# A change to a kernel

A Trainium2 kernel in raw Bass. Each change is traced through the code before it is run; then its result is given, and at the end why.

## The inputs

From the reference program:

~~~python
D_MODEL = 1024
BATCH = 1
SEQ = 512
DEPTH = 1
MEM_LEN = 256
ATTN_HEADS = 16
ATTN_KV_HEADS = 4
HEAD_DIM = 64
WINDOW = 128
BLOCK = 128
SSD_EXPAND = 2
D_INNER = SSD_EXPAND * D_MODEL
SSD_HEAD_DIM = 64
SSD_HEADS = D_INNER // SSD_HEAD_DIM
SSD_GROUPS = 8
D_STATE = 128
CONV_K = 5
CHUNK = 128
X_HEADS = 4
X_HEAD_DIM = 128
D_FF = 4 * D_MODEL
EPS = 1e-6
Q_W = ATTN_HEADS * HEAD_DIM
KV_W = ATTN_KV_HEADS * HEAD_DIM
BC_W = SSD_GROUPS * D_STATE
XBC_W = D_INNER + 2 * BC_W
DT_W = 2 * SSD_HEADS
GATE_W = 2 * D_MODEL
OFF_K = Q_W
OFF_V = OFF_K + KV_W
OFF_Z = OFF_V + KV_W
OFF_XBC = OFF_Z + D_INNER
OFF_DT = OFF_XBC + XBC_W
OFF_GATE = OFF_DT + DT_W
D_IN_PROJ = OFF_GATE + GATE_W
CHUNK_2 = 64
ROPE_THETA = 10000.0
A_HEADS = 8
A_DK = 64
A_DV = 64
CONV_K_2 = 4
B_HEADS = 8
B_KV_HEADS = 2
B_HD = 64
IDX_HEADS = 8
IDX_HD = 64
TOPK_MAX = 256
N_GROUPS = 4
EXPERTS_PER_GROUP = 4
N_EXPERTS = N_GROUPS * EXPERTS_PER_GROUP
TOPK_IN_GROUP = 2
D_EXPERT = 256
A_QK_W = A_HEADS * A_DK
def setup_inputs(seed=0):
    out = dict(first_inputs(seed))
    for name, value in second_inputs(seed + 1).items():
        if name != "x":
            out[name + "_2"] = value
    return out
def setup_inputs(seed=0):
    import zlib
    import numpy as np
    out = dict(_drawn_inputs(seed))
    spreads = {}
    factors = {'attn_sink': 7.432,
     'conv_b': 2.708,
     'd_skip': 3.666,
     'norm_cross': 5.583,
     'norm_mem': 5.48,
     'b_gate_2': 5.098,
     'a_norm_g_2': 3.445,
     'b_router_group_2': 27.217,
     'b_router_expert_2': 12.046,
     'final_norm_g_2': 8.0,
     'norm_ffn': 3.907,
     'norm2_g_2': 3.138}
    for name, (base, spread) in spreads.items():
        noise = np.random.default_rng([zlib.crc32(name.encode()), seed]).standard_normal(out[name].shape)
        drawn = base * np.exp(spread * noise) if base else spread * noise
        out[name] = jnp.asarray(drawn.astype(out[name].dtype))
    for name, factor in factors.items():
        out[name] = (out[name] * factor).astype(out[name].dtype)
    return out
~~~

## The kernel

This version passes the check below. Parts that the changes do not touch are left out, as marked.

~~~python
from contextlib import ExitStack
import numpy as np
import concourse.bass as bass
from concourse import mybir
ALU = mybir.AluOpType
ACT = mybir.ActivationFunctionType
F32 = mybir.dt.float32
I32 = mybir.dt.int32
F32R = mybir.dt.float32r
AX = mybir.AxisListType
P = 128
T = 512
NT = T // P
D = 1024
DC = D // P
BANK = 512
EPS = 1e-6
# ... lines 18 to 35 left out
BH, BKV = 8, 2
# ... lines 37 to 39 left out
EXPERTS, EG, DE = 16, 4, 256
# ... lines 41 to 56 left out
class Core:
    def __init__(self, nc, ctx):
        self.nc, self.ctx = nc, ctx
        self.ps = ctx.enter_context(nc.psum_tensor("ps", [P, 8, BANK], F32))
        self.ring = ctx.enter_context(nc.sbuf_tensor("ring", [P, 2, 4096], F32))
# ... lines 62 to 101 left out
        for at in (hi_at, lo_at):
# ... lines 103 to 114 left out
    def take(self, *shape):
        n = int(np.prod(shape))
        assert self.top + n <= self.arena_size, (self.top, n)
        v = self.arena[:, self.top:self.top + n]
        self.top += n
        if len(shape) == 2:
            v = v.rearrange("p (a b) -> p a b", a=shape[0])
        elif len(shape) == 3:
            v = v.rearrange("p (a b c) -> p a b c", a=shape[0], b=shape[1])
        elif len(shape) == 4:
            v = v.rearrange("p (a b c d) -> p a b c d", a=shape[0], b=shape[1], c=shape[2])
        return v
# ... lines 127 to 150 left out
class Signal:
    def __init__(self, sem, base):
        self.sem, self.base = sem, base
    def at(self, n):
        return self.sem, self.base + n
class Beside:
    def __init__(self, steps, costs=None, at=None, **engines):
        self.steps, self.engines, self.at = steps, engines, at
# ... lines 159 to 171 left out
class Project:
    SLOT = 2048
    RAW = 4
    def __init__(self, core, jobs, repeat=1, start=None, params=None, lead=None, beside=None, between_loads=None,
                 banks=4, rests="dve"):
        self.BANKS, self.rests = banks, rests
        self.core, self.repeat, self.pair, self.start = core, repeat, core.weights, start
# ... lines 179 to 183 left out
        count = {"act": 0, "dve": 0}
# ... lines 185 to 205 left out
        self.count, self.chunks, self.follows = count, chunks, follows
# ... lines 207 to 231 left out
    def raw(self, k):
        par = k % self.RAW
        half = self.core.ring[:, par // 2, :]
        return half[:, (par % 2) * self.SLOT:(par % 2 + 1) * self.SLOT]
    def sync(self, sp):
        core = self.core
# ... lines 238 to 270 left out
        core, n = self.core, self.width(k)
# ... lines 272 to 274 left out
    def split_lo(self, eng, k, r):
        core, n = self.core, self.width(k)
        eng.wait_ge(core.hi_made, self.slot0 + k + 1 + r * self.n)
        eng.tensor_tensor(self.pair.lo[:, self.home(k), 0:n], self.raw(k)[:, 0:n],
                          self.pair.hi[:, self.home(k), 0:n].bitcast(F32), ALU.subtract).then_inc(core.split, 1)
    def wait_needs(self, eng, step, r):
        if step["needs"]:
            for e, c in step["needs"].items():
                if c:
                    eng.wait_ge(self.core.unit_stored[e], self.stored0[e] + c + r * self.count[e])
# ... lines 285 to 314 left out
    def source_lo(self, dve, k, r):
        if k < self.n and self.plan[k]["source"]:
            step = self.plan[k]
            j = step["j"]
            for c in range(j.kc):
                dve.wait_ge(self.core.pair_hi, self.chunk0 + step["chunks"] + c + 1 + r * self.chunks)
                dve.tensor_tensor(j.act.lo[:, c, 0:j.nt], j.source[:, c, 0:j.nt],
                                  j.act.hi[:, c, 0:j.nt].bitcast(F32), ALU.subtract).then_inc(self.core.pair_made, 1)
    def multiply(self, pe, k, r):
        core, nc = self.core, self.core.nc
# ... lines 325 to 331 left out
        for u in range(j.per_slot):
            m = first + u
            bank = m % self.BANKS
            if m >= self.BANKS or self.repeat > 1:
                e, c, f, _ = self.units[m - self.BANKS]
# ... lines 337 to 339 left out
                pe.wait_ge(core.unit_stored[e], self.stored0[e] + c + r * self.count[e])
# ... lines 341 to 362 left out
    def put(self, eng, name, k, r):
        core, step = self.core, self.plan[k]
        j, i, first = step["j"], step["i"], step["first"]
        for u in range(j.per_slot):
            m = first + u
            self.aside(name, eng, self.pieces_before(k, u + 1))
            if j.on == name:
                eng.wait_ge(core.unit_ready, self.unit0 + m + 1 + r * len(self.units))
                if j.with_last:
                    e, c = self.units[m - j.per_slot][:2]
                    eng.wait_ge(core.unit_stored[e], self.stored0[e] + c + r * self.count[e])
# ... lines 374 to 444 left out
def columns_of(w, kc, width, base=0, row0=0):
    view = w.rearrange("(k p) n -> p k n", p=P)
    return lambda i, r: view[:, row0:row0 + kc, base + i * width:base + (i + 1) * width]
class NormedPair:
    def __init__(self, core, src, gain, root, whole, pair, may_write):
        self.core, self.src, self.gain, self.root, self.whole, self.pair = core, src, gain, root, whole, pair
# ... lines 451 to 462 left out
    def vector(self, dve, c):
# ... lines 464 to 466 left out
        if 1 <= c <= DC:
            dve.wait_ge(self.core.pair_hi, self.chunk0 + c)
            dve.tensor_tensor(self.pair.lo[:, c - 1, :], self.whole[:, c - 1, :], self.pair.hi[:, c - 1, :].bitcast(F32),
                              ALU.subtract).then_inc(self.core.pair_made, 1)
class TokenScale:
    def __init__(self, core, src, sq, scale, diag, small):
        self.core, self.src, self.sq, self.scale, self.diag, self.small = core, src, sq, scale, diag, small
        self.n_squares, self.n_summed, self.n_var, self.n_root = core.norm_counts(DC + 1, 2, 2, 1)
    def scalar(self, act):
        squares, summed, var_ready, root_ready = self.core.norm_sems
        v, r, a = self.small
        for c in range(DC):
            act.activation(self.sq[:, c, :], self.src[:, c, :], ACT.Square).then_inc(squares, 1)
        act.wait_ge(var_ready, self.n_var + 1)
        act.activation(r, v, ACT.Sqrt).then_inc(root_ready, 1)
    def tensor(self, pe, step):
        core = self.core
# ... lines 484 to 494 left out
    def vector(self, dve):
        core = self.core
# ... lines 497 to 507 left out
        dve.tensor_scalar(v, core.ps[:, 4, 0:NT], 1.0 / D, EPS, ALU.mult, ALU.add).then_inc(var_ready, 1)
# ... lines 509 to 515 left out
class TokenScaleOfTwo:
    def __init__(self, core, src, sq, moving, scale, diag, one, both, small):
        self.core, self.src, self.sq, self.moving, self.scale, self.diag = core, src, sq, moving, scale, diag
        self.one, self.both, self.small = one, both, small
        self.n_squares, self.n_summed, self.n_var, self.n_root = core.norm_counts(DC, 2, 3, 2)
    def scalar(self, act):
        squares, summed, var_ready, root_ready = self.core.norm_sems
        v, r, a = self.small
        for c in range(DC):
            act.activation(self.sq[:, c, :], self.src[:, c, :], ACT.Square).then_inc(squares, 1)
        for n, root in enumerate((self.one, r)):
            act.wait_ge(var_ready, self.n_var + n + 1)
            act.activation(root, v, ACT.Sqrt).then_inc(root_ready, 1)
    def tensor(self, pe, step):
        core = self.core
# ... lines 531 to 543 left out
    def vector(self, dve):
        core = self.core
# ... lines 546 to 549 left out
        dve.tensor_scalar(v, sums[:, :, 0], 1.0 / D, EPS, ALU.mult, ALU.add).then_inc(var_ready, 1)
# ... lines 551 to 556 left out
        dve.tensor_scalar(v, a, EPS, None, ALU.add).then_inc(var_ready, 1)
# ... lines 558 to 577 left out
def mixer_kernel(nc, IN, out, debug):
    with ExitStack() as ctx:
        core = Core(nc, ctx)
        ps = core.ps
        sem = core.semaphore
        core.norm_sems = [core.semaphore(n) for n in ("squares_ready", "squares_summed", "variance_ready", "root_ready")]
        core.scaled, core.scaled_count = core.semaphore("norm_scaled"), 0
# ... lines 585 to 588 left out
        core.ident = core.take(P)
        core.ones = core.take(P)
        LE, GT, LT, GE = (core.take(P) for _ in range(4))
# ... lines 592 to 595 left out
        pieces, at = [], 0
        for name, n in (("norm_mix", 8), ("norm_cross", 8), ("norm_mem", 8), ("norm_ffn", 8), ("norm_final", 8),
                        ("ssd_norm", 16), ("conv_b", 32), ("conv_w", 160), ("norm1_g_2", 8), ("norm2_g_2", 8),
                        ("b_gate_2", 16), ("conv_w_2", 48), ("final_norm_g_2", 8)):
            flat = IN[name]
            flat = {1: lambda a: a.rearrange("(r c) -> r c", c=P),
# ... lines 602 to 613 left out
        core.top = -(-core.top // 8) * 8
        x_at = core.top
        xT = core.take(DC, T)
# ... lines 617 to 624 left out
        def stage_load():
# ... lines 626 to 645 left out
            def vector(dve):
                dve.memset(rows, 0.0).then_inc(s_prow, 1)
                for c in range(DC // 2):
                    dve.wait_ge(s_turned, c + 1)
                    dve.tensor_copy(xT[:, c, :], ps[:, c, :]).then_inc(s_copied, 1)
# ... lines 651 to 672 left out
        def turn(src, dst, chunks, nt=T):
            base = turns[0]
# ... lines 675 to 680 left out
            def vector(dve):
                for c in range(chunks):
                    dve.wait_ge(s_turned_to, base + c + 1)
# ... lines 684 to 742 left out
        def softplus_vector(dve, part, x, scratch, ready, base):
# ... lines 744 to 748 left out
            elif part == 1:
                dve.wait_ge(ready[1], base + 1)
# ... lines 751 to 771 left out
        def stage_attention():
# ... lines 773 to 792 left out
            U = HEADS * NT
            top, shift, total, den = (core.take(U) for _ in range(4))
# ... lines 795 to 852 left out
            def park_x(sp):
                core.begin(sp, before)
                sp.dma_start(x_parked, xT).then_inc(s_x_parked, 16)
# ... lines 856 to 972 left out
            def scalar(act, u):
                if u == 31:
                    act.wait_ge(softplus_sems[0], 1)
                    act.activation(soft[0], soft[0], ACT.Exp).then_inc(softplus_sems[1], 1)
                if 4 <= u < U + 4:
# ... lines 978 to 983 left out
                    act.activation(pr[:, n % PR, 0:w + 1], s[:, n % S, 0:w + 1], ACT.Exp, bias=shift[:, n:n + 1],
                                   accum_out=total[:, n:n + 1]).then_inc(probs_ready, 1)
# ... lines 986 to 1040 left out
        def softplus(x, u, a, b, ready, base, act_too):
# ... lines 1042 to 1045 left out
            def scalar(act):
                act.wait_ge(r0, base + 1)
                act.activation(u, u, ACT.Exp).then_inc(r1, 1)
            return vector, scalar
        expert_signals, router_signals = [], []
        def stages_ssd(attnT, gate_a):
# ... lines 1052 to 1092 left out
            def decay_vector(dve, step):
# ... lines 1094 to 1107 left out
                if step == 4:
# ... lines 1109 to 1120 left out
                    dve.tensor_tensor(rounded[turn_lo][0:2 * H, :], rounded[turn_lo][0:2 * H, :].bitcast(F32),
                                      rounded[turn_hi][0:2 * H, :].bitcast(F32), ALU.subtract).then_inc(s_a_ready, 1)
            def decay_scalar(act, step):
                if step == 0:
                    act.wait_ge(s_par, 48)
                    act.activation(alog, alog, ACT.Exp).then_inc(s_a, 1)
# ... lines 1127 to 1132 left out
                if step == 2:
                    act.wait_ge(s_sums, 1)
                    flat = lambda t: t.rearrange("p d c h -> p (d c h)")
                    act.activation(flat(into), ps[:, 4, 0:2 * NT * H], ACT.Exp)
                    act.activation(flat(whole), ps[:, 5, 0:2 * NT * H], ACT.Exp)
                    act.activation(flat(wst), ps[:, 6, 0:2 * NT * H], ACT.Exp).then_inc(s_exp, 1)
# ... lines 1139 to 1194 left out
            ss, vv, rr, aa = (core.take(NT) for _ in range(4))
# ... lines 1196 to 1198 left out
            later = dict(zip(
# ... lines 1200 to 1210 left out
            (w_landed0, w_landed1, u_ready, u_copied, z_ready, z_stored, conv_ready, feat_ready, turned,
             tok_ready, xw_ready, st_ready, prev_ready, cb_ready, cb_read, am_ready, diff_ready, ex_ready, m_ready,
             y_ready, y_read, y_done, ss_ready, v_ready, root_ready, y_final, y_turned, y_stored, diag_done, pads_zeroed) = (
                sem(f"ssd_{n}" + (f"_then_expert_{later[n]}" if n in later else "")) for n in (
# ... lines 1215 to 1222 left out
            w_hi, w_split = (sem(f"ssd_{n}_then_expert_{later[n]}") for n in ("weights_hi_made", "weights_split"))
# ... lines 1224 to 1312 left out
            def ssd_tensor(pe):
# ... lines 1314 to 1354 left out
                def front(g, turn_last):
                    for j in range(3):
# ... lines 1357 to 1362 left out
                        mm.then_inc(turned, 1)
# ... lines 1364 to 1415 left out
            def ssd_scalar(act):
                def weights_hi(g, n):
                    src, hi, _ = weights_of(n)
# ... lines 1419 to 1446 left out
                def to_tokens(g):
                    for j in range(3):
                        act.wait_ge(turned, g * 3 + (j + 1))
# ... lines 1450 to 1457 left out
                def decay(g, n):
# ... lines 1459 to 1461 left out
                    act.activation(ex[:, n // 2 % 2, n % 2, :], ps[:, SUMS[n % 2], :], ACT.Exp).then_inc(ex_ready, 1)
# ... lines 1463 to 1473 left out
                def square(g, c):
# ... lines 1475 to 1477 left out
                    act.activation(junk[:, c % 2, :], y[:, c, :], ACT.Square, accum_out=ss[:, c:c + 1]).then_inc(ss_ready, 1)
# ... lines 1479 to 1498 left out
                def root(g):
                    act.wait_ge(v_ready, g + 1)
                    act.activation(rr, vv, ACT.Sqrt).then_inc(root_ready, 1)
# ... lines 1502 to 1542 left out
            def ssd_vector(dve):
                def weights_lo(g, n):
                    src, hi, lo = weights_of(n)
                    dve.wait_ge(w_hi, g * 5 + (n + 1))
                    dve.tensor_tensor(lo, src, hi.bitcast(F32), ALU.subtract).then_inc(w_split, 1)
# ... lines 1548 to 1611 left out
                def norm(g):
                    dve.wait_ge(ss_ready, g * 4 + 4)
                    dve.tensor_scalar(vv, ss, 1.0 / GW, EPS, ALU.mult, ALU.add).then_inc(v_ready, 1)
# ... lines 1615 to 1663 left out
            def unpark(sp):
# ... lines 1665 to 1669 left out
                sp.dma_start(xT, x_parked).then_inc(s_unparked, 16)
# ... lines 1671 to 1693 left out
            flat = hT.rearrange("p c t -> p (c t)")
# ... lines 1695 to 1716 left out
            def mem_scalar(act, step):
                if step == 1:
                    act.wait_ge(s_turned_to, mem_turned + 4)
                    for b in range(4):
                        src = ps[:, 4 + b, :].rearrange("p (c t) -> p c t", c=2)
                        act.activation(memT[:, 2 * b:2 * b + 2, :], src, ACT.Copy)
                        act.activation(mem_sq[:, 2 * b:2 * b + 2, :], src, ACT.Square).then_inc(mem_squares, 1)
                if step == 3:
                    act.wait_ge(mem_var, n_var + 1)
                    act.activation(mem_r, mem_v, ACT.Sqrt).then_inc(mem_root, 1)
            def mem_vector(dve, step):
                if step == 3:
                    dve.wait_ge(mem_summed, n_summed + 1)
                    dve.tensor_scalar(mem_v, ps[:, 4, 0:MEM], 1.0 / D, EPS, ALU.mult, ALU.add).then_inc(mem_var, 1)
# ... lines 1731 to 1760 left out
        def stages_cross(memT):
# ... lines 1762 to 1768 left out
            U = X_HEADS * NT
            shift, total, den = (core.take(U) for _ in range(3))
# ... lines 1771 to 1841 left out
            def scalar(act):
                for u in range(U + 2):
                    if u < U:
# ... lines 1845 to 1847 left out
                        act.activation(pr[:, u % 3, :], ps[:, u % 3, 0:MEM], ACT.Exp, bias=shift[:, u:u + 1],
                                       accum_out=total[:, u:u + 1]).then_inc(probs_ready, 1)
# ... lines 1850 to 1901 left out
        def stages_second():
# ... lines 1903 to 1947 left out
            s_pos, s_inv, s_trig, s_fturned, s_copied2, s_padded = (
                sem(f"sparse_{n}") for n in ("positions_landed", "frequencies_made", "sines_ready", "turned", "copied",
# ... lines 1950 to 1957 left out
            def params(sp):
                core.begin(sp, before)
                sp.dma_start(x_parked, xT).then_inc(s_x_parked, 16)
# ... lines 1961 to 2036 left out
            def conv_vector(dve, n):
# ... lines 2038 to 2061 left out
                if n == 21:
                    dve.drain()
                    dve.tensor_scalar(v, v, EPS, None, ALU.add).then_inc(v_ready, 1)
# ... lines 2065 to 2074 left out
            def conv_scalar(act, n):
                if n == 0:
# ... lines 2077 to 2080 left out
                    act.activation(alog, alog, ACT.Exp).then_inc(s_a, 1)
# ... lines 2082 to 2100 left out
                if 17 <= n < 21:
# ... lines 2102 to 2104 left out
                    act.activation(squares[:, n - 17, :], tok[:, n - 17, 0:2 * AH * AD], ACT.Square).then_inc(sq_ready, 1)
                if n == 21:
                    act.wait_ge(v_ready, 1)
                    act.activation(norm_r[1], norm_r[0], ACT.Sqrt).then_inc(root_ready, 1)
# ... lines 2109 to 2164 left out
            tmp = core.take(2, 8 * 32)
# ... lines 2166 to 2184 left out
            shift, total, den = (core.take(NT, BH) for _ in range(3))
# ... lines 2186 to 2216 left out
            for place, t in enumerate(ORDER):
                table += [("score", t, h) for h in range(IH)]
                cost += [0.3] * IH
                waiting = [n for n, (of, _) in enumerate(batches) if of in ORDER[:place] and n >= probs]
# ... lines 2221 to 2480 left out
            base = r_at + 4 * T
# ... lines 2482 to 2484 left out
            U = core.take(2 * 4 * AD)
# ... lines 2486 to 2542 left out
            X, XT, NTr = ([[ring[:, 4 * i + 2 * par + h] for h in range(2)] for par in range(2)] for i in range(3))
# ... lines 2544 to 2556 left out
            (steps, sums, decays, prods, n_made, n_turned, nt_copied, lmasked, y_made, y_copied, z_made, x_up,
             uw_ready, uw_copied, ws_ready, v_made, out_made, state_up, qk_made, x_start, x_turned, xt_copied) = (
                sem(f"delta_{n}_") for n in names)
# ... lines 2560 to 2738 left out
            def delta_scalar(act):
                def decays_of(n):
# ... lines 2741 to 2743 left out
                    for d in range(2):
                        act.wait_ge(sums, 2 * n + d + 1)
                        act.activation(E[:, d, :], start_bank[d], ACT.Exp).then_inc(decays, 1)
# ... lines 2747 to 2791 left out
            def delta_vector(dve):
# ... lines 2793 to 2808 left out
                def start_x(c):
# ... lines 2810 to 2815 left out
                    for h in range(2):
                        dve.tensor_tensor(X[c % 2][h], over(core.ident), X[c % 2][h], ALU.subtract).then_inc(x_start, 1)
                def start_xt(c):
# ... lines 2819 to 2824 left out
                    for h in range(2):
                        dve.tensor_tensor(XT[c % 2][h], over(core.ident), XT[c % 2][h], ALU.subtract).then_inc(x_start, 1)
                def new_values(c):
                    dve.wait_ge(ws_ready, c + 1)
                    dve.tensor_tensor(V, U, scan_bank[0], ALU.subtract).then_inc(v_made, 1)
# ... lines 2830 to 2904 left out
            def out_scalar(act, step):
                if step == 0:
                    for t in range(NT):
                        act.activation(sqs[:, t, :], O[:, t, 0:512], ACT.Square).then_inc(osq, 1)
                if step == 1:
                    act.wait_ge(ov, 1)
                    act.activation(r, v, ACT.Sqrt).then_inc(oroot, 1)
# ... lines 2912 to 2918 left out
            def out_vector(dve, step):
                if step == 0:
# ... lines 2921 to 2926 left out
                    dve.tensor_scalar(v, v, 1.0 / AD, EPS, ALU.mult, ALU.add).then_inc(ov, 1)
# ... lines 2928 to 2961 left out
            def gates_and_stream(sp):
# ... lines 2963 to 2965 left out
                sp.dma_start(xT, x_parked).then_inc(s_unparked, 16)
# ... lines 2967 to 2997 left out
        def stages_moe():
            LG = EG + EXPERTS
            SPARE = TILES - EXPERTS
            x_tok = core.take(NT, D)
            up_raw = [core.ring[:, i // 2, i % 2 * 2048:(i % 2 + 1) * 2048] for i in range(4)] + \
                [core.take(2048) for _ in range(2)]
            down_raw = [core.take(2048) for _ in range(2)]
            share = core.take(2, NT)
            var_in, root_in, newton_in = (core.take(NT) for _ in range(3))
            slot_i, expert_i = core.take(2, NT).bitcast(I32), core.take(8).bitcast(I32)
            rows_i = core.take(TILES + 1).bitcast(I32)
            mark = core.top
            wP = [core.take_pair(DC, 2 * DE) for _ in range(2)]
# ... lines 3011 to 3017 stand in the diff
            lane = core.take(P)
            core.top = core.weights_at - 192
# ... lines 3020 to 3024 left out
            tile_of, place_in = core.take(2 * NT), core.take(2 * NT)
            ss = core.take(NT, 2)
# ... lines 3027 to 3033 stand in the diff
            spare_f, slot_f = core.take(SPARE), core.take(2, NT)
            assert core.top <= core.weights_at - 192
# ... lines 3036 to 3038 left out
            small = xT.rearrange("p c t -> p (c t)")
# ... lines 3040 to 3051 left out
            squares = core.take(NT, D)
            var, root, newton = (core.take(NT) for _ in range(3))
            core.top = mark
            (in_squares, in_var, in_root, in_scale, gained, gained_turned, weights_scaled, in_scaled) = router_signals
            s_up, s_down, s_router, s_h, s_y, s_back = (
                [sem(f"expert_{n}_{i}") for i in range(k)] for n, k in (
# ... lines 3058 to 3060 left out
            (logits_made, turned, places_made, x_copied, consts, arg_ready, exps, sel_made, sums_made, slots_made, spares_made, w_hi, w_split, rows_turned, rows_hi, rows_split, up_made, silu_made, act_made, act_turned, act_copied, down_made, y_act, y_dve, joined, sq_made, var_made, root_made, normed) = expert_signals
            w1v = IN["w_exp_gate_2"][0].rearrange("e (p k) n -> e p k n", p=P)
            w3v = IN["w_exp_up_2"][0].rearrange("e (p k) n -> e p k n", p=P)
# ... lines 3064 to 3069 stand in the diff
                return view[e] if isinstance(e, int) else view[bass.ds(e, 1)].rearrange("a p k n -> (a p) k n")
            def prefetch(sp):
# ... lines 3072 to 3077 left out
                sp.dma_start(rb[:, EG:LG], broadcast(IN["b_router_expert_2"], EXPERTS)).then_inc(s_router[0], 16)
# ... lines 3079 to 3089 left out
            def sync(sp):
                for t in range(NT):
                    sp.wait_ge(*in_scaled.at(NT + t + 1))
# ... lines 3093 to 3111 left out
                sp.dma_start(gain, broadcast(IN["final_norm_g_2"], D)).then_inc(s_router[0], 16)
                for t in range(NT):
                    sp.wait_ge(*normed.at(t + 1))
# ... lines 3115 to 3130 stand in the diff
                mm.then_inc(logits_made.sem, 1)
                for n in range(2 * NT):
# ... lines 3133 to 3141 stand in the diff
                                                 gained_x[:, 4 * half + c, t * P:(t + 1) * P], core.ident)
# ... lines 3143 to 3150 stand in the diff
                                          stop=n == 2 * NT - 1)
                mm.then_inc(rows_listed, 1)
                def turn_rows(i):
# ... lines 3154 to 3158 left out
                    for k in range(DC):
                        mm = nc.tensor.transpose(ps[:, k // 4, k % 4 * P:(k % 4 + 1) * P],
                                                 row_raw[i % 2].rearrange("p (m k) -> p k m", k=DC)[:, k, :], core.ident)
# ... lines 3162 to 3195 left out
                def turn_last_parts():
# ... lines 3197 to 3199 left out
                    mm.then_inc(sums_made.sem, 1)
                def join_rows():
                    pe.wait_ge(*exps.at(2))
# ... lines 3203 to 3231 left out
            def scalar(a):
# ... lines 3233 to 3242 left out
                def rows_hi_(i):
                    for half in range(2):
                        a.wait_ge(*rows_turned.at(2 * i + half + 1))
                        if i >= 2:
# ... lines 3247 to 3275 stand in the diff
                    if t:
                        a.wait_ge(*act_turned.at(t))
                        a.activation(actT[(t - 1) % 2], ps[:, 4, 0:DE].rearrange("p (k n) -> p k n", k=2), ACT.Copy)\
# ... lines 3279 to 3284 left out
                        if t >= 3:
                            a.wait_ge(s_y[(t - 1) % 2], 16 * ((t - 1) // 2))
                        a.activation(y[(t - 1) % 2][:, 0:512], ps[:, 5, :], ACT.Copy).then_inc(y_act.sem, 1)
# ... lines 3288 to 3294 stand in the diff
                for t in range(NT):
                    a.wait_ge(*joined.at(t + 1))
                    a.activation(squares[:, t, :], x_tok[:, t, :], ACT.Square, accum_out=var[:, t:t + 1])\
                        .then_inc(sq_made.sem, 1)
                    if t % 2:
                        a.wait_ge(*var_made.at(t // 2 + 1))
                        a.activation(root[:, t - 1:t + 1], var[:, t - 1:t + 1], ACT.Sqrt).then_inc(root_made.sem, 1)
            def row_max(dve, dst, src):
                dve.tensor_reduce(dst, src, AX.X, ALU.max)
                dve.drain()
            def along(t):
                return t.unsqueeze(2).to_broadcast([P, NT, EG])
            def first_of(dve, one, src, top):
                ranks = rank.unsqueeze(1).to_broadcast([P, NT, EG])
                dve.tensor_tensor(one, src, along(top), ALU.is_equal)
                dve.drain()
                dve.tensor_tensor(one, one, ranks, ALU.mult)
                dve.drain()
                row_max(dve, best, one)
                dve.tensor_tensor(one, ranks, along(best), ALU.is_equal)
                dve.drain()
            def in_norm(dve):
# ... lines 3317 to 3336 stand in the diff
                dve.tensor_tensor(logit, logit, rb.unsqueeze(1).to_broadcast([P, NT, LG]), ALU.add)
                dve.drain()
                dve.tensor_copy(g4, logit[:, :, 0:EG])
# ... lines 3340 to 3346 stand in the diff
                dve.drain()
# ... lines 3348 to 3367 stand in the diff
                for one, chosen in ((top1, first16), (one2, second16)):
                    dve.tensor_tensor(chosen.rearrange("p t (g k) -> p t g k", g=EG),
                                      one1.unsqueeze(3).to_broadcast([P, NT, EG, EG]),
# ... lines 3371 to 3376 stand in the diff
                    dve.tensor_reduce(share[:, n, :], tmp, AX.X, ALU.add)
                    dve.drain()
                dve.tensor_tensor(sm, share[:, 0, :], share[:, 1, :], ALU.add)
                dve.drain()
                dve.reciprocal(sm, sm)
                dve.drain()
                dve.tensor_tensor(sm, sm, mm1, ALU.mult)
                dve.drain()
                for n in range(2):
# ... lines 3386 to 3400 stand in the diff
                    dve.drain()
                    dve.scalar_tensor_tensor(out=extra, in0=count, scalar=k * P + 0.5, in1=extra, op0=ALU.is_gt, op1=ALU.add)
                dve.drain()
# ... lines 3404 to 3406 left out
                for n in (1, 2, 4, 8):
                    dve.tensor_copy(b[:, 0:n], a[:, 0:n])
                    dve.tensor_tensor(b[:, n:EXPERTS], a[:, n:EXPERTS], a[:, 0:EXPERTS - n], ALU.add)
                    dve.drain()
                    a, b = b, a
                dve.tensor_tensor(b, a, extra, ALU.subtract)
                dve.tensor_tensor(ends, a.unsqueeze(1).to_broadcast([P, SPARE, EXPERTS]), order, ALU.is_le)
                dve.drain()
                dve.tensor_scalar(b, b, float(EXPERTS - 1), float(P), ALU.add, ALU.mult)
                dve.tensor_reduce(spare_f, ends, AX.X, ALU.add)
                dve.drain()
# ... lines 3418 to 3423 stand in the diff
                dve.tensor_tensor(el16, el16, slots16.unsqueeze(1).to_broadcast([P, NT, EXPERTS]), ALU.mult)
                dve.tensor_tensor(place, place, base16.unsqueeze(1).to_broadcast([P, NT, EXPERTS]), ALU.add)
                dve.drain()
                dve.tensor_tensor(place, place, el16, ALU.add)
                dve.drain()
                for chosen in (first16, second16):
                    dve.tensor_tensor(chosen, chosen, place, ALU.mult)
                dve.drain()
                for n, chosen in enumerate((first16, second16)):
                    dve.tensor_reduce(slot_f[:, n, :], chosen, AX.X, ALU.add)
# ... lines 3434 to 3438 left out
                dve.tensor_reduce(tile_of, over_edge, AX.X, ALU.add)
                dve.tensor_tensor(in_tile, over_edge[:, :, 0:TILES], over_edge[:, :, 1:TILES + 1], ALU.subtract)
                dve.drain()
                dve.scalar_tensor_tensor(out=place_in, in0=tile_of, scalar=-float(P), in1=slots, op0=ALU.mult, op1=ALU.add)
                dve.tensor_tensor(row_in_tile, in_tile, token.unsqueeze(2).to_broadcast([P, 2 * NT, TILES]), ALU.mult)
                dve.drain()
# ... lines 3445 to 3450 stand in the diff
                dve.wait_ge(rows_listed, 1)
                dve.tensor_copy(rows_i[:, 0:TILES], ps[:, 1, 0:TILES])
                dve.drain().then_inc(slots_made.sem, 1)
            def vector(dve):
                def weights_lo(i):
                    for j in range(2):
                        n = 2 * (i % 3) + j
                        dve.wait_ge(*w_hi.at(2 * i + j + 1))
                        dve.tensor_tensor(wP[i % 2].lo[:, :, j * DE:(j + 1) * DE],
                                          up_raw[n].rearrange("p (k n) -> p k n", k=DC),
                                          wP[i % 2].hi[:, :, j * DE:(j + 1) * DE].bitcast(F32), ALU.subtract)\
                            .then_inc(w_split.sem, 1)
                def rows_lo(i):
                    for half in range(2):
                        dve.wait_ge(*rows_hi.at(2 * i + half + 1))
# ... lines 3466 to 3492 left out
                def join(t):
# ... lines 3494 to 3498 left out
                    for half in range(2):
                        part = x_tok[:, t, half * 512:(half + 1) * 512]
                        ins = dve.tensor_tensor(part, ps[:, JOIN_BANKS[t][half], :], part, ALU.add)
                    ins.then_inc(joined.sem, 1)
                def variance(t):
                    dve.wait_ge(*sq_made.at(t + 2))
                    dve.tensor_scalar(var[:, t:t + 2], var[:, t:t + 2], 1.0 / D, EPS, ALU.mult, ALU.add)\
                        .then_inc(var_made.sem, 1)
                def roots(t):
                    dve.wait_ge(*root_made.at(t // 2 + 1))
                    newton_rsqrt(core, dve, *(z[:, t:t + 2] for z in (var, root, newton)))
                def scaled(t):
# ... lines 3511 to 3516 stand in the diff
                variance(0)
                roots(0)
# ... lines 3519 to 3526 left out
            def pool(gp):
                gp.iota(base16, pattern=[[P, EXPERTS]], base=0, channel_multiplier=0, allow_small_or_imprecise_dtypes=True)
# ... lines 3529 to 3582 left out
        core.top = mark2
# ... lines 3584 to 3586 left out
        core.top = mark2 = core.top - DC * T
# ... lines 3588 to 3593 left out
        core.top = mark2
# ... lines 3595 to 3616 left out
        with nc.Block() as block:
            @block.sync
            def _(sp):
# ... lines 3620 to 3624 left out
            def _(pe):
                program(pe, "pe")
            @block.vector
            def _(dve):
                program(dve, "dve")
            @block.scalar
            def _(act):
                program(act, "act")
            @block.gpsimd
            def _(gp):
                program(gp, "pool")
_DEBUG = {}
def kernel(**inputs):
# ... lines 3638 to 3641 left out
    for name, value in inputs.items():
        a = np.ascontiguousarray(value)
        arrays[f"in_{name}"] = a
        IN[name] = nc.dram_tensor(f"in_{name}", a.shape, mybir.dt.from_np(a.dtype), kind="ExternalInput").ap()
# ... lines 3646 to 3653 left out
~~~

## The check

Each version is built for the chip and then run in the instruction-level simulator with its race detector on. The run must end, and the outputs must be finite and agree with the reference within bounds. A version can fail by a data race, a semaphore race, a deadlock, NaN or inf, wrong values, a read of memory that it has not written, or a refusal by the build. The simulator fills memory that was never written with NaN and refuses most reads of bytes that still belong to an earlier tile.

## Change 1, to the kernel above

~~~diff
--- before.py
+++ after.py
@@ -3011,7 +3011,7 @@
             after = core.top
             rowsP = [core.take_pair(DC, P) for _ in range(2)]
             core.top = after
-            squares_in = core.take(2 * NT, 512)
+            squares_in = core.take(DC, T)
             of_slot = core.take(2 * NT, P)
             over_edge = core.take(2 * NT, TILES + 1)
             in_tile, row_in_tile = core.take(2 * NT, TILES), core.take(2 * NT, TILES)
@@ -3027,7 +3027,7 @@
             rank, best = core.take(EG), core.take(NT)
             g4, e4, one1, one2, top1, tmp = (core.take(NT, EG) for _ in range(6))
             el16, mm1, mm2, sm = core.take(NT, EXPERTS), core.take(NT), core.take(NT), core.take(NT)
-            first16, second16, sel, place, total = (core.take(NT, EXPERTS) for _ in range(5))
+            first16, second16, sel, place = (core.take(NT, EXPERTS) for _ in range(4))
             base16, slots16 = core.take(EXPERTS), core.take(EXPERTS)
             count, extra, scan_a, scan_b = (core.take(EXPERTS) for _ in range(4))
             ends, order = core.take(SPARE, EXPERTS), core.take(SPARE, EXPERTS)
@@ -3064,6 +3064,7 @@
             w2v = IN["w_exp_down_2"][0].rearrange("e (p k) n -> e p k n", p=P)
             wg = IN["w_router_group_2"][0].rearrange("(k p) n -> p k n", p=P)
             we = IN["w_router_expert_2"][0].rearrange("(k p) n -> p k n", p=P)
+            squares_summed = Signal(weights_scaled.sem, weights_scaled.base)
             before = len(stages)
             split_before = core.slots
             def of_expert(view, e):
@@ -3115,16 +3116,14 @@
                     sp.dma_start(out[0, t * P:(t + 1) * P, :], x_tok[:, t, :]).then_inc(s_out, 16)
                 sp.wait_ge(s_out, 16 * NT)
             def tensor(pe):
-                for n in range(2 * NT):
-                    t, half = n // 2, n % 2
-                    if n >= 6:
-                        pe.wait_ge(*x_copied.at(n - 5))
-                    for c in range(4):
-                        mm = nc.tensor.transpose(ps[:, 2 + n % 6, c * P:(c + 1) * P],
-                                                 xT[:, 4 * half + c, t * P:(t + 1) * P], core.ident)
-                    mm.then_inc(turned.sem, 1)
                 pe.wait_ge(*weights_scaled.at(1))
                 for t in range(NT):
+                    if t == NT - 1:
+                        pe.wait_ge(*squares_summed.at(2))
+                        for s in range(NT):
+                            mm = nc.tensor.matmul(ps[:, 1, s:s + 1], squares_in[:, 0, s * P:(s + 1) * P], core.ones[:, 0:1],
+                                                  start=True, stop=True)
+                        mm.then_inc(logits_made.sem, 1)
                     for c in range(DC):
                         mm = nc.tensor.matmul(ps[:, 0, t * 32:t * 32 + LG], xT[:, c, t * P:(t + 1) * P], wr[:, c, :],
                                               start=c == 0, stop=c == DC - 1)
@@ -3133,9 +3132,7 @@
                     half, t = n // NT, n % NT
                     if t == 0:
                         pe.wait_ge(*gained.at(4 * (half + 1)))
-                    if n < 6:
-                        pe.wait_ge(*x_copied.at(n + 7 if n < 2 else n + 1))
-                    else:
+                    if n >= 6:
                         pe.wait_ge(*in_scaled.at(n - 5))
                     for c in range(4):
                         mm = nc.tensor.transpose(ps[:, 2 + n % 6, c * P:(c + 1) * P],
@@ -3143,8 +3140,24 @@
                     mm.then_inc(gained_turned.sem, 1)
                 pe.wait_ge(*sel_made.at(1))
                 flat = sel.rearrange("p t e -> p (t e)")
-                nc.tensor.matmul(ps[:, 0, 0:64], LT, flat, start=True, stop=True)
-                nc.tensor.matmul(ps[:, 0, 64:128], core.ones, flat, start=True, stop=True).then_inc(sums_made.sem, 1)
+                nc.tensor.matmul(ps[:, 1, 64:128], core.ones, flat, start=True, stop=True).then_inc(sums_made.sem, 1)
+                nc.tensor.matmul(ps[:, 0, 0:64], LT, flat, start=True, stop=False)
+                for t in range(NT - 1):
+                    later = NT - 1 - t
+                    mm = nc.tensor.matmul(ps[:, 0, (t + 1) * EXPERTS:NT * EXPERTS].rearrange("p (t e) -> p t e", t=later),
+                                          core.ones, sel[:, t:t + 1, :].to_broadcast([P, later, EXPERTS]),
+                                          start=False, stop=t == NT - 2)
+                mm.then_inc(sums_made.sem, 1)
+                for n in range(2 * NT):
+                    t, half = n // 2, n % 2
+                    if n < 2:
+                        pe.wait_ge(*in_scaled.at(n + 7))
+                    if n >= 6:
+                        pe.wait_ge(*x_copied.at(n - 5))
+                    for c in range(4):
+                        mm = nc.tensor.transpose(ps[:, 2 + n % 6, c * P:(c + 1) * P],
+                                                 xT[:, 4 * half + c, t * P:(t + 1) * P], core.ident)
+                    mm.then_inc(turned.sem, 1)
                 pe.wait_ge(*places_made.at(1))
                 for n in range(2 * NT):
                     mm = nc.tensor.matmul(ps[:, 1, 0:TILES], of_slot[:, n, :], row_in_tile[:, n, :], start=n == 0,
@@ -3247,29 +3260,32 @@
                             a.wait_ge(*up_made.at(i - 1))
                         a.activation(rowsP[i % 2].hi[:, 4 * half:4 * half + 4, :],
                                      ps[:, half, :].rearrange("p (k n) -> p k n", k=4), ACT.Copy).then_inc(rows_hi.sem, 1)
-                for n in range(2 * NT):
-                    a.wait_ge(*x_copied.at(n + 1))
-                    a.activation(squares_in[:, n, :], x_tok[:, n // 2, n % 2 * 512:(n % 2 + 1) * 512], ACT.Square,
-                                 accum_out=ss[:, n // 2, n % 2:n % 2 + 1]).then_inc(in_squares.sem, 1)
-                a.wait_ge(*in_var.at(1))
-                a.activation(root_in, var_in, ACT.Sqrt).then_inc(in_root.sem, 1)
                 for c in range(DC):
+                    a.activation(squares_in[:, c, :], xT[:, c, :], ACT.Square).then_inc(in_squares.sem, 1)
+                for c in range(DC):
+                    if c == 4:
+                        a.wait_ge(*in_var.at(1))
+                        a.activation(root_in, var_in, ACT.Sqrt).then_inc(in_root.sem, 1)
                     a.activation(gained_x[:, c, :], xT[:, c, :], ACT.Copy, scale=col["norm2_g_2"][:, c:c + 1])\
                         .then_inc(gained.sem, 1)
-                a.wait_ge(*arg_ready.at(1))
-                a.activation(g4, g4, ACT.Exp)
-                a.activation(e4, e4, ACT.Exp)
-                a.drain().then_inc(exps.sem, 1)
                 a.wait_ge(*in_scale.at(1))
                 for n in range(2 * NT):
                     half, t = n // NT, n % NT
                     a.wait_ge(*gained_turned.at(n + 1))
                     a.activation(h_tok[:, t, half * 512:(half + 1) * 512], ps[:, 2 + n % 6, :], ACT.Copy,
                                  scale=root_in[:, t:t + 1]).then_inc(in_scaled.sem, 1)
+                a.wait_ge(*arg_ready.at(1))
+                a.activation(g4, g4, ACT.Exp)
+                a.activation(e4, e4, ACT.Exp)
+                a.drain().then_inc(exps.sem, 1)
                 def gate_hidden(t):
                     a.wait_ge(*up_made.at(t + 1))
                     a.activation(silu[t % 2], ps[:, 2 + t % 2, 0:DE], ACT.Silu).then_inc(silu_made.sem, 1)
                 weights_hi(0)
+                for n in range(2 * NT):
+                    a.wait_ge(*turned.at(n + 1))
+                    a.activation(x_tok[:, n // 2, n % 2 * 512:(n % 2 + 1) * 512], ps[:, 2 + n % 6, :], ACT.Copy)\
+                        .then_inc(x_copied.sem, 1)
                 rows_hi_(0)
                 weights_hi(1)
                 for t in range(TILES + 1):
@@ -3288,7 +3304,7 @@
                     if t == LAST:
                         gate_hidden(t)
                     if t == LAST - 7:
-                        a.wait_ge(*sums_made.at(2))
+                        a.wait_ge(*sums_made.at(3))
                         a.activation(last_turned.rearrange("p t n -> p (t n)"), ps[:, 7, :], ACT.Copy).then_inc(exps.sem, 1)
                     if t + 2 < TILES:
                         weights_hi(t + 2)
@@ -3317,20 +3333,21 @@
                 dve.wait_ge(s_router[0], 64)
                 dve.tensor_tensor(wr, wr, col["norm2_g_2"].unsqueeze(2).to_broadcast([P, DC, LG]), ALU.mult)\
                     .then_inc(weights_scaled.sem, 1)
-                for n in range(2 * NT):
-                    dve.wait_ge(*turned.at(n + 1))
-                    dve.tensor_copy(x_tok[:, n // 2, n % 2 * 512:(n % 2 + 1) * 512], ps[:, 2 + n % 6, :])\
-                        .then_inc(x_copied.sem, 1)
-                dve.wait_ge(*in_squares.at(2 * NT))
-                dve.tensor_tensor(var_in, ss[:, :, 0], ss[:, :, 1], ALU.add)
-                dve.drain()
-                dve.tensor_scalar(var_in, var_in, 1.0 / D, EPS, ALU.mult, ALU.add).then_inc(in_var.sem, 1)
+                for c in range(1, DC):
+                    if c == 1:
+                        dve.wait_ge(*in_squares.at(1))
+                    dve.wait_ge(*in_squares.at(c + 1))
+                    dve.tensor_tensor(squares_in[:, 0, :], squares_in[:, 0, :], squares_in[:, c, :], ALU.add)
+                    dve.drain()
+                dve.drain().then_inc(squares_summed.sem, 1)
+                dve.wait_ge(*logits_made.at(1))
+                dve.tensor_scalar(var_in, ps[:, 1, 0:NT], 1.0 / D, EPS, ALU.mult, ALU.add).then_inc(in_var.sem, 1)
                 dve.wait_ge(*in_root.at(1))
                 newton_rsqrt(core, dve, var_in, root_in, newton_in)
                 dve.drain().then_inc(in_scale.sem, 1)
             def router(dve):
                 dve.wait_ge(*consts.at(1))
-                dve.wait_ge(*logits_made.at(1))
+                dve.wait_ge(*logits_made.at(2))
                 dve.tensor_tensor(logit, ps[:, 0, 0:NT * 32].rearrange("p (t n) -> p t n", t=NT)[:, :, 0:LG],
                                   root_in.unsqueeze(2).to_broadcast([P, NT, LG]), ALU.mult)
                 dve.drain()
@@ -3340,7 +3357,6 @@
                 dve.drain()
                 row_max(dve, mm1, g4)
                 first_of(dve, one1, g4, mm1)
-                dve.tensor_tensor(g4, g4, along(mm1), ALU.subtract)
                 dve.tensor_tensor(el16.rearrange("p t (g k) -> p t g k", g=EG),
                                   logit[:, :, EG:LG].rearrange("p t (g k) -> p t g k", g=EG),
                                   one1.unsqueeze(3).to_broadcast([P, NT, EG, EG]), ALU.mult)
@@ -3348,20 +3364,12 @@
                 dve.tensor_reduce(e4, el16.rearrange("p t (g k) -> p t k g", g=EG), AX.X, ALU.add)
                 dve.drain()
                 row_max(dve, mm2, e4)
+                first_of(dve, top1, e4, mm2)
+                dve.tensor_tensor(g4, g4, along(mm1), ALU.subtract)
                 dve.tensor_tensor(e4, e4, along(mm2), ALU.subtract)
-                dve.drain().then_inc(arg_ready.sem, 1)
-                dve.wait_ge(*exps.at(1))
-                dve.tensor_reduce(mm1, g4, AX.X, ALU.add)
-                dve.tensor_reduce(mm2, e4, AX.X, ALU.add)
-                dve.drain()
-                dve.reciprocal(mm1, mm1)
-                dve.reciprocal(mm2, mm2)
-                dve.drain()
-                dve.tensor_tensor(e4, e4, along(mm2), ALU.mult)
-                dve.drain()
-                row_max(dve, sm, e4)
-                first_of(dve, top1, e4, sm)
-                dve.scalar_tensor_tensor(out=tmp, in0=top1, scalar=-2.0, in1=e4, op0=ALU.mult, op1=ALU.add)
+                dve.drain()
+                dve.scalar_tensor_tensor(out=tmp, in0=top1, scalar=-3.0e38, in1=e4, op0=ALU.mult, op1=ALU.add)\
+                    .then_inc(arg_ready.sem, 1)
                 dve.drain()
                 row_max(dve, sm, tmp)
                 first_of(dve, one2, tmp, sm)
@@ -3371,6 +3379,16 @@
                                       one.unsqueeze(2).to_broadcast([P, NT, EG, EG]), ALU.mult)
                 dve.drain()
                 dve.tensor_tensor(sel, first16, second16, ALU.add).then_inc(sel_made.sem, 1)
+            def shares(dve):
+                dve.wait_ge(*exps.at(1))
+                dve.tensor_reduce(mm1, g4, AX.X, ALU.add)
+                dve.tensor_reduce(mm2, e4, AX.X, ALU.add)
+                dve.drain()
+                dve.reciprocal(mm1, mm1)
+                dve.reciprocal(mm2, mm2)
+                dve.drain()
+                dve.tensor_tensor(e4, e4, along(mm2), ALU.mult)
+                dve.drain()
                 for n, one in enumerate((top1, one2)):
                     dve.tensor_tensor(tmp, e4, one, ALU.mult)
                     dve.drain()
@@ -3386,15 +3404,7 @@
                     dve.tensor_tensor(share[:, n, :], share[:, n, :], sm, ALU.mult)
             def places(dve):
                 dve.wait_ge(*sums_made.at(1))
-                dve.tensor_copy(total, ps[:, 0, 64:128].rearrange("p (t e) -> p t e", t=NT))
-                dve.tensor_copy(place[:, 0, :], ps[:, 0, 0:EXPERTS])
-                dve.drain()
-                for t in range(1, NT):
-                    if t > 1:
-                        dve.tensor_tensor(total[:, t - 1, :], total[:, t - 2, :], total[:, t - 1, :], ALU.add)
-                        dve.drain()
-                    dve.tensor_tensor(place[:, t, :], ps[:, 0, t * EXPERTS:(t + 1) * EXPERTS], total[:, t - 1, :], ALU.add)
-                dve.tensor_tensor(count, total[:, NT - 2, :], total[:, NT - 1, :], ALU.add)
+                dve.tensor_reduce(count, ps[:, 1, 64:128].rearrange("p (t e) -> p e t", t=NT), AX.X, ALU.add)
                 dve.drain()
                 dve.tensor_scalar(extra, count, P + 0.5, None, ALU.is_gt)
                 for k in (2, 3):
@@ -3418,6 +3428,9 @@
                 dve.tensor_tensor(slots16, b, base16, ALU.subtract)
                 dve.tensor_scalar(spare_f, spare_f, float(EXPERTS - 1), None, ALU.min)
                 dve.drain()
+                dve.wait_ge(*sums_made.at(2))
+                dve.tensor_copy(place.rearrange("p t e -> p (t e)"), ps[:, 0, 0:NT * EXPERTS])
+                dve.drain()
                 dve.tensor_scalar(el16, place, P - 0.5, None, ALU.is_gt)
                 dve.tensor_copy(expert_i[:, 0:SPARE], spare_f)
                 dve.drain().then_inc(spares_made.sem, 1)
@@ -3445,6 +3458,7 @@
                 dve.tensor_tensor(of_slot, place_in.unsqueeze(2).to_broadcast([P, 2 * NT, P]),
                                   lane.unsqueeze(1).to_broadcast([P, 2 * NT, P]), ALU.is_equal)
                 dve.drain().then_inc(places_made.sem, 1)
+                shares(dve)
                 dve.tensor_scalar(slot_f, slot_f, LAST * P - 1.0, None, ALU.min)
                 dve.drain()
                 dve.tensor_copy(slot_i, slot_f)
@@ -3511,6 +3525,7 @@
                     dve.scalar_tensor_tensor(out=x_tok[:, t, :], in0=x_tok[:, t, :], scalar=root[:, t:t + 1], in1=gain,
                                              op0=ALU.mult, op1=ALU.mult).then_inc(normed.sem, 1)
                 dve.wait_ge(*consts.at(2))
+                dve.wait_ge(*x_copied.at(2 * NT))
                 join(0)
                 join(1)
                 join(2)
~~~

### Trace

1. Hunks in order.
- `squares_in` becomes `take(DC, T)`. `total` is dropped. `squares_summed` is an alias of `weights_scaled`.
- PE: the eight `turned` transposes of `xT` leave the head. Four one-column matmuls into bank 1 are added before the last logits tile. The first gained transposes lose their `x_copied` waits. The column totals go to bank 1, columns 64:128, and the prefix sums accumulate in bank 0. The `turned` transposes now follow.
- ACT: squares come from `xT`, the root sits inside the gain loop, the exponentials follow `h_tok`, and ACT now does the `x_tok` copies. The `sums_made` wait becomes 3.
- DVE: it adds squares, reads bank 1, waits for `logits_made` 2, picks the top two before any exponential, moves `shares` after `places_made`, computes `count` by a reduce, copies `place`, and waits for `x_copied` 8 before the joins.

2. Space. The old `squares_in` has 8*512 = 4096 words and the new one has 8*512 = 4096, so later offsets stand. `total` frees 4*16 = 64 words. `ss` stays allocated without a printed use. No growth.

3. Shared semaphore. Can `squares_summed.at(2)` be met early? The printed increments are the `wr` multiply (1) and `dve.drain().then_inc(squares_summed.sem, 1)` (2), both on DVE in that order. PE waits for 1 before logits and for 2 at `t == NT - 1`. A value of 2 requires the final drain. Closed for the printed uses; the base is set in a left-out line and the alias copies it.

4. Squares. ACT increments `in_squares` eight times, c = 0..7. DVE at c=1 waits for 1, then 2, adds chunk 1 to chunk 0 and drains. At c=4 it waits for 5, at c=7 for 8. A drain follows every in-place add, which meets the Vector page's warning about same-engine read-after-write. PE then multiplies `squares_in[:, 0, s*P:(s+1)*P]` as the stationary [128,128] operand with `core.ones[:, 0:1]`. The result at partition p, column s is the sum over channels for token s*128+p. This is the layout of `var_in`, and 1/D plus EPS follows. Both operands are F32 in SBUF and the output is one bank. Closed.

5. Do four starts in bank 1 destroy earlier columns? The Trainium skill, in its PSUM page, says the first-matmul flag clears bits and not data. Each column is a complete group, so columns 0..3 all survive. The fourth matmul increments `logits_made` to 1, and DVE reads bank 1 while PE writes bank 0 for t=3. Different banks, no collision.

6. First writes without the old waits. ACT now starts with `squares_in` and a read of `xT`, where it used to wait for `x_copied`. PE already read `xT` at the head with no printed stage-local wait, but that does not prove ordering for ACT. The stage entry in `program` and the head of `scalar` (3233 to 3242) are left out, so any hazard against the previous stage cannot be decided here.

7. Wait cycle test. ACT does chunks 0..3 of gain and waits for `in_var`. DVE needs `logits_made` 1, PE needs `squares_summed` 2, and DVE needs `in_squares` 8, issued before the gain loop. ACT takes the root, DVE refines it, and `in_scale` rises. PE needs `gained` 4 and then 8, which ACT gives after the root. PE at n=6 waits for `in_scaled` 1 and at n=7 for 2, which ACT gives from transposes 0 and 1. ACT then waits for `arg_ready`, which DVE gives after `logits_made` 2, the end of the logits. No cycle.

8. Exponentials against selection. `first_of(dve, top1, e4, mm2)` reads `e4` before its subtraction and ends in a drain. Both subtractions are drained before `tmp`. `arg_ready` hangs on the `tmp` instruction, the last DVE reader of `e4` before the exponentials. Afterwards DVE touches `tmp`, `sm`, `one2`, `best` and the chosen masks, never `g4` or `e4`. `shares` waits for `exps` 1, raised by ACT's drain. No race.

9. Values of the selection. For the top lane `tmp` is -3.0e38 plus 0, inside fp32 range; for others it is `e4` unchanged. Exponential and division by a positive sum preserve order, so the second choice is the same except for rounding ties. `mm1` becomes 1/sum(exp) as before and multiplies the normalised shares. `top1` and `one2` are separate takes, and printed `places` lines write neither. Closed.

10. Prefix sums. The `LT` matmul starts columns 0:64. Then t=0 adds tile 0 to columns 16:64 with later=3; t=1 adds tile 1 to 32:64 with later=2; t=2 adds tile 2 to 48:64 with later=1 and stops. Tile 3 thus has its own prefix plus tiles 0, 1 and 2, which the old `total` chain gave. Every accumulated column had its bit set by the first matmul, and the interposed totals matmul lies in another bank. The stride-0 moving view has shape [P, later, 16], matching the output. Correct.

11. `sums_made`: totals give 1, the last prefix matmul 2, `turn_last_parts` 3. DVE waits for 1, then 2; ACT waits for `at(3)`. All come from PE, whose matmuls complete in program order by the TensorE page. `count` reduces over t with e outermost, four tiles per expert. The bank 1 read overlaps PE's bank 0 writes only. `rows_listed` rewrites bank 1 after `places_made`, which is after that read. `rows_listed` is also behind PE's moved transposes.

12. Moved transposes. n=0 waits for `in_scaled` 7 and n=1 for 8, freeing banks 2 and 3 from gained transposes 6 and 7. Banks 4..7 are free by 8 as well. n=6 waits for `x_copied` 1 and n=7 for 2. ACT copies each after `turned` n+1. Up matmuls reuse banks 2 and 3 only with rows from `rows_hi_(0)`, which ACT issues after all eight copies; `turn_rows` uses banks 0 and 1. Closed.

13. Is ACT's `turned` wait a cycle? PE needs `sel_made`, then `in_scaled` 7 and 8, all earlier on ACT. DVE's `shares` needs `exps`, also earlier. `weights_hi(0)` needs loads whose waits are partly left out, but it keeps its place after the scaled copies. No printed cycle.

14. Does `xT` still hold the residual when transposed late? `small = xT.rearrange(...)` shows that its bytes are reused, and the views (3040 to 3051) are left out. Anything fed by the gathered rows needs `slots_made`, hence `rows_listed`, hence the moved transposes by PE order. Buffers such as `h_tok` or constants, if placed there, would be overwritten too early. Their placement is not printed, so this remains the main risk and not a finding.

15. `x_tok` readers. DVE now waits for `x_copied.at(2 * NT)` before `join(0)`, replacing its former ownership of the copies. The final squares on ACT wait for `joined`. Closed.

16. Weighing. No printed line yields a fault: counts, banks, drains and the prefix algebra agree. The riskiest new access is the late PE read of `xT`. The `rows_listed` order closes it against row-driven buffers, and only unseen placements could break it. A pass is the forecast.

Verdict before the run: it passes the check (chance of passing: 80 in 100).

### Result

The version passed the check.

## Why change 1 passed

A near version failed with a data race:

~~~text
PsumBankConflict: PSUM bank conflict (core 0): DVE READ(ps) and the earlier PE WRITE(ps) both use PSUM bank 0, partitions 0-31, and nothing orders them: the earlier instruction is PE instruction #9510 and engine DVE is only synchronized with PE instructions through #9506.
Prior Instruction I-10656 :  PE Matmult out=[dt.float32@ps_set+48:[[4096, 128], [1, 16]]] in=[dt.float32@arena_set+35132:[[44800, 128], [1, 16]], dt.float32@arena_set+128:[[44800, 128], [1, 128]]] start_tensor_calc=False stop_tensor_calc=True tile_size=(128, 128) tile_position=(0, 0)  update:S[ssd_weighted_ready_then_expert_choice_sums_made]++1
[cut]
~~~

From that version to this one:

~~~diff
--- before.py
+++ after.py
@@ -3141,5 +3141,5 @@
                 pe.wait_ge(*sel_made.at(1))
                 flat = sel.rearrange("p t e -> p (t e)")
-                nc.tensor.matmul(ps[:, 0, 64:128], core.ones, flat, start=True, stop=True).then_inc(sums_made.sem, 1)
+                nc.tensor.matmul(ps[:, 1, 64:128], core.ones, flat, start=True, stop=True).then_inc(sums_made.sem, 1)
                 nc.tensor.matmul(ps[:, 0, 0:64], LT, flat, start=True, stop=False)
                 for t in range(NT - 1):
@@ -3405,5 +3405,5 @@
             def places(dve):
                 dve.wait_ge(*sums_made.at(1))
-                dve.tensor_reduce(count, ps[:, 0, 64:128].rearrange("p (t e) -> p e t", t=NT), AX.X, ALU.add)
+                dve.tensor_reduce(count, ps[:, 1, 64:128].rearrange("p (t e) -> p e t", t=NT), AX.X, ALU.add)
                 dve.drain()
                 dve.tensor_scalar(extra, count, P + 0.5, None, ALU.is_gt)
~~~

`places` can start while PE is still building the prefix sums. It waits only for `sums_made.at(1)`, raised by the totals matmul issued first, and then reduces `ps[:, 1, 64:128]`. The `LT` matmul and the three accumulating ones may still be writing columns 0:64 of bank 0. Putting the totals in bank 1 keeps the two engines apart. The bank 0 read, the `tensor_copy` into `place`, comes after `sums_made.at(2)`, which the last prefix matmul raises.

The near version held the totals at `ps[:, 0, 64:128]`, disjoint columns but the same bank. Its message names PE #9510 writing `ps_set+48`, 16 columns with `start_tensor_calc=False stop_tensor_calc=True`: the `t == NT - 2` matmul that fills 48:64. DVE was synchronized only through #9506. Four instructions separate these, which fits the `LT` matmul plus three accumulations after the totals matmul. The DVE instruction is cut from the message, but the only differing lines are the totals matmul and the `count` reduce, and the later bank 0 read waits for `sums_made.at(2)`, raised by the matmul the message names, so the reader is the `count` reduce.

The deciding rule is in the message and in the PSUM page of the Trainium skill: two engines must be ordered per bank and quadrant, whatever the columns. `rows_listed` rewrites bank 1 only after `places_made`, which follows the reduce.

On a chip. No chip run of this version is shown, and a pass in the simulator leaves that open.

The trace in hindsight. The forecast was right. Step 11 decided it: totals 1, last prefix matmul 2, `turn_last_parts` 3, with the early read in bank 1.

Step 7 is false in "PE needs `gained` 4 and then 8, which ACT gives after the root": `gained` reaches 4 at c=3, before the root at `c == 4`; only 5 to 8 follow it. No cycle arises either way.

Step 10 is false in "the interposed totals matmul": that matmul is issued before the `LT` matmul, so nothing stands between the `LT` matmul and its accumulations. The prefix algebra is unaffected.

Step 13 is loose in "all earlier on ACT": `sel_made` is raised by DVE, and only `in_scaled` 7 and 8 come from ACT. `sel_made` does not wait for `exps`, so there is still no cycle.

Step 11 is false in "overlaps PE's bank 0 writes only": the moved transposes into banks 2 to 7 can also overlap the bank 1 read, harmlessly.

Steps 3, 6, 13 and 14 rested partly on left-out lines. The pass shows no fault in the simulator from the semaphore base, the stage entry, the load waits or the late `xT` read.

To carry over. When a matmul result is signalled early so that VectorE can read it while TensorE continues, check that the matmuls issued after that signal write another PSUM bank (or quadrant), not merely other columns, until the read is ordered before them.
